# A change to a kernel

A Trainium2 kernel in raw Bass. Each change is traced through the code before it is run; then its result is given, and at the end why.

## The inputs

From the reference program:

~~~python
D_MODEL = 1024
BATCH = 1
SEQ = 256
DEPTH = 2
N_MIXERS = 2
N_RET_LAYERS = (DEPTH + 1) // 2
N_MLA_LAYERS = DEPTH // 2
MIX_WIDTH = D_MODEL
MEM_LEN = 256
MEM_HEADS = 4
MEM_HEAD_DIM = 64
MEM_WIDTH = MEM_HEADS * MEM_HEAD_DIM
TOK_WIDTH = MIX_WIDTH - MEM_WIDTH
RET_HEADS = 6
RET_DK = 128
RET_DV = TOK_WIDTH // RET_HEADS
RET_CHUNK = 128
RET_IN = 4 * TOK_WIDTH + MEM_WIDTH
MLA_HEADS = 6
MLA_NOPE = 64
MLA_ROPE = 32
MLA_DV = TOK_WIDTH // MLA_HEADS
MLA_Q_RANK = 256
MLA_KV_RANK = 128
MLA_IN = MLA_Q_RANK + MLA_KV_RANK + MLA_ROPE + MEM_WIDTH
MLA_SCALE = (MLA_NOPE + MLA_ROPE) ** -0.5
Q_BLOCK = 128
D_FF = 2816
FFN_RES_WEIGHT = 0.5
ROPE_THETA = 10000.0
NORM_EPS = 1e-6
MIX_WIDTH_2 = D_MODEL
ATTN_HEADS = 8
ATTN_HEAD_DIM = 64
ATTN_DIM = ATTN_HEADS * ATTN_HEAD_DIM
CONV_DIM = D_MODEL // 4
CONV_WIDTH = 3
POOL_WINDOWS = (2, 4, 8, 16)
N_POOL_GROUPS = len(POOL_WINDOWS)
POOL_DIM = D_MODEL // 4
POOL_GD = POOL_DIM // N_POOL_GROUPS
RMS_EPS = 1e-6
def setup_inputs(seed=0):
    out = dict(first_inputs(seed))
    for name, value in second_inputs(seed + 1).items():
        if name != "x":
            out[name + "_2"] = value
    return out
def setup_inputs(seed=0):
    import zlib
    import numpy as np
    out = dict(_drawn_inputs(seed))
    spreads = {}
    factors = {'mem_norm': 6.028,
     'ret_head_norm': 7.554,
     'mla_q_norm': 4.536,
     'mla_kv_norm': 3.075,
     'pool_scale_2': 3.431}
    for name, (base, spread) in spreads.items():
        noise = np.random.default_rng([zlib.crc32(name.encode()), seed]).standard_normal(out[name].shape)
        drawn = base * np.exp(spread * noise) if base else spread * noise
        out[name] = __import__('jax').numpy.asarray(drawn.astype(out[name].dtype))
    for name, factor in factors.items():
        out[name] = (out[name] * factor).astype(out[name].dtype)
    return out
~~~

## The kernel

This version passes the check below. Parts that the changes do not touch are left out, as marked.

~~~python
import math
from contextlib import ExitStack
import numpy as np
import concourse.bass as bass
from concourse import mybir
P = 128
S = 256
T = S // P
D = 1024
KD = D // P
FF = 2816
SLOT = 2048
SC = SLOT // KD
RING = 3
CHUNKS = FF // SC
# ... lines 16 to 18 left out
QKW = NOPE + ROPE
MH, MD = 4, 64
# ... lines 21 to 24 left out
N_MEM, N_FFN, N_RET, N_MLA, N_STICK, N_WO = 4, 3 * CHUNKS, 13, 5, 10, 4
SUBLAYERS = ("ffn", "ret", "ffn", "ffn", "mla", "ffn", "ffn", "stick", "ffn", "ffn", "stick", "ffn")
SLOTS_OF = {"ffn": N_FFN, "ret": N_RET + N_WO, "mla": N_MLA + N_WO, "stick": N_STICK + N_WO}
CONST = {}
# ... lines 29 to 46 left out
def constants():
# ... lines 48 to 59 left out
    diag = p < np.arange(P)[None, :]
# ... lines 61 to 70 left out
def build(nc, ins, out):
# ... lines 72 to 74 left out
    with ctx:
        sb = lambda name, shape, dt=f32: ctx.enter_context(nc.sbuf_tensor(name, shape, dt))
        ps = lambda name, n: ctx.enter_context(nc.psum_tensor(name, [P, n], f32))
        sem = lambda name: ctx.enter_context(nc.semaphore(name))
        raw = sb("raw", [P, RING, SLOT])
        w_hi = sb("w_hi", [P, RING, SLOT], f32r)
        w_lo = sb("w_lo", [P, RING, SLOT], f32r)
        x = sb("x", [P, T, D])
        xn = sb("xn", [P, T, D])
        h_both = sb("h_both", [P, KD, 2, S], f32r)
        h_hi, h_lo = h_both[:, :, 0, :], h_both[:, :, 1, :]
        m_hi = sb("m_hi", [P, KD, S], f32r)
        m_lo = sb("m_lo", [P, KD, S], f32r)
        act_hi, act_lo = m_hi[:, 0:2, :], m_lo[:, 0:2, :]
        junk = sb("junk", [P, D], mybir.dt.bfloat16)
        upd = sb("upd", [P, D])
        pre_gain = sb("pre_gain", [P, D])
        post_gain = sb("post_gain", [P, D])
        stat = sb("stat", [P, 32])
        row_scale = sb("row_scale", [P, S])
        row_diag = upd[:, 0:S].rearrange("p (a b) -> p a b", a=T)
        const = sb("const", [P, KEPT])
        minus_half = sb("minus_half", [P, 16])
        mk_T = sb("mk_T", [P, 2, 2, S])
        mv = sb("mv", [P, 2, 2, S])
# ... lines 100 to 105 left out
        cst = lambda name: const[:, CONST[name][0]:CONST[name][1]]
        ident = cst("ident")
# ... lines 108 to 131 left out
        mem_rows = af.take(T, D)
# ... lines 133 to 156 left out
        small = sb("small", [P, 2, 8])
        pool_w = sb("pool_w", [P, 2, P])
        c_gain = sb("c_gain", [P, QR + KVR])
        rope_sw = sb("rope_sw", [P, 2 * S])
        rope_t = sb("rope_t", [P, 2 * S])
        bn = sb("bn", [P, 2 * HEADS_R, 6])
# ... lines 163 to 169 stand in the diff
        down = [ps("down0", 1024), ps("down1", 1024)]
        gate_banks = ps("gate_banks", 1024)
        bank0, bank1 = up_banks[:, 0:512], up_banks[:, 512:1024]
        bank6, bank7 = gate_banks[:, 0:512], gate_banks[:, 512:1024]
        gate_parts = gate_banks[:, :].rearrange("p (a b c) -> p a b c", a=2, b=2)
        up_parts = up_banks[:, :].rearrange("p (a b c) -> p a b c", a=2, b=2)
        row_bank, turn_bank = down[0][:, 0:S], down[1][:, 0:512]
        gemm_bank = [bank0, bank1]
        mid = [down[0][:, 0:512], down[0][:, 512:1024], down[1][:, 0:512], down[1][:, 512:1024]]
# ... lines 179 to 182 left out
        raw_in = [sem(f"raw_in{r}") for r in range(RING)]
        hi_ready, lo_ready = sem("hi_ready"), sem("lo_ready")
        slot_done, first_half = sem("slot_done"), sem("first_half")
# ... lines 186 to 189 left out
        square, update = sem("square"), sem("update")
        post_ss, post_rs, x_new = sem("post_ss"), sem("post_rs"), sem("x_new")
        post_sq = sem("post_sq")
        diag_ready, row_mm, row_ready = sem("diag_ready"), sem("row_mm"), sem("row_ready")
        gate_side_out, gate_summed, up_side_out, up_out = (sem(n) for n in ("gate_side_out", "gate_summed", "up_side_out", "up_out"))
        gate_out, gate_scaled, trig_scaled = sem("gate_out"), sem("gate_scaled"), sem("trig_scaled")
        pre_ss, pre_rs, pre_xn = sem("pre_ss"), sem("pre_rs"), sem("pre_xn")
# ... lines 197 to 203 stand in the diff
        ang_ready, trig_ready, table_ready = sem("ang_ready"), sem("trig_ready"), sem("table_ready")
        expo_ready, decay_ready = sem("expo_ready"), sem("decay_ready")
        evac = sem("evac")
# ... lines 207 to 218 left out
        s_cs, s_min, s_exp, s_out, s_hi, s_lo = (sem(n) for n in ("s_cs", "s_min", "s_exp", "s_out", "s_hi", "s_lo"))
        conv_done, conv_hi, conv_lo = sem("conv_done"), sem("conv_hi"), sem("conv_lo")
# ... lines 221 to 227 stand in the diff
        for kind in SUBLAYERS:
            first_slot.append(n)
            n += SLOTS_OF[kind]
# ... lines 231 to 237 stand in the diff
            if value > 0:
                eng.wait_ge(s, value)
        def linker(eng, s):
            count = [0]
            def link(instruction):
                count[0] += 1
                instruction.then_inc(s, 1)
                eng.wait_ge(s, count[0])
# ... lines 246 to 249 left out
        def _(sp):
            def slot(n, src, width=SLOT, at=None):
                r = n % RING
                m = n if at is None else at
                if at is not None or n >= RING:
                    sp.wait_ge(lo_ready, m - RING + 1)
                dst = raw[:, r, 0:width]
                if len(src.shape) == 3:
                    dst = dst.rearrange("p (a b) -> p a b", a=src.shape[1])
# ... lines 259 to 278 stand in the diff
            slot(3, mem_w(3))
            def tables_in():
                sp.dma_start(const[:, 2 * P:KEPT], ins["const"][:, 2 * P:KEPT]).then_inc(const_in, 16)
                sp.dma_start(offsets, ins["const"][:, KEPT:N_CONST].rearrange("p (a b) -> p a b", a=2)).then_inc(small_in, 16)
                sp.dma_start(pos_row[:, :], ins["positions"][0, :].partition_broadcast(P)).then_inc(small_in, 16)
                sp.dma_start(pos_col[:, :], ins["positions"][0, :].rearrange("(t p) -> p t", p=P), allow_slow_non_contiguous=True).then_inc(small_in, 16)
                sp.dma_start(lgd[:, :], ins["ret_log_decay"].rearrange("a b c -> (a b c)").partition_broadcast(P)).then_inc(small_in, 16)
                sp.dma_start(hgain[:, :], ins["ret_head_norm"].rearrange("a b c -> (a b c)").partition_broadcast(P)).then_inc(small_in, 16)
                sp.dma_start(c_gain[:, 0:QR], ins["mla_q_norm"][0, :].partition_broadcast(P)).then_inc(small_in, 16)
                sp.dma_start(c_gain[:, QR:QR + KVR], ins["mla_kv_norm"][0, :].partition_broadcast(P)).then_inc(small_in, 16)
# ... lines 289 to 367 left out
        def _(pe):
            mm, tr = nc.tensor.matmul, nc.tensor.transpose
# ... lines 370 to 397 left out
            def gemm_rows_into(n, o, t, k_tiles, width, c0, n_cols, hi, lo):
                r = n % RING
                for i, k in enumerate(k_tiles):
                    c = i * width + c0
                    ts = slice(t * P, (t + 1) * P)
# ... lines 403 to 405 left out
                    last = mm(o, lo[:, k, ts], w_hi[:, r, c:c + n_cols], start=False, stop=end)
                return last
            def rows_of(n, bank, t, hi=h_hi, lo=h_lo):
                return gemm_rows_into(n, bank[:, t * S:(t + 1) * S], t, range(KD), SC, 0, SC, hi, lo)
            def gemm_rows(n, bank):
                take(n)
# ... lines 412 to 429 stand in the diff
                    last = mm(o, hi[:, k, ts], w_lo[:, (n + s) % RING, k * SC:(k + 1) * SC], start=False, stop=(k == KD - 1))
                return last
            def both_slots(w, n, k):
                r = sorted((n % RING, (n + 1) % RING))
                return w[:, r[0]:r[1] + 1:r[1] - r[0], k * SC:(k + 1) * SC]
            def high_both(n, bank, p, t, hi, lo):
                pe.wait_ge(hi_ready, n + 2)
                o, ts = bank[:, :].rearrange("p (a b) -> p a b", a=2), slice(t * P, (t + 1) * P)
                for a, done in ((hi, h_hi_done), (lo, h_lo_done)):
                    for k in range(KD):
                        if k % 4 == 0:
                            pe.wait_ge(done, 4 * p + 2 * t + k // 4 + 1)
                        mm(o, a[:, k, ts], both_slots(w_hi, n, k), start=(a is hi and k == 0), stop=False)
            def low_both(n, bank, t, hi, ks=range(KD)):
                o, ts = bank[:, :].rearrange("p (a b) -> p a b", a=2), slice(t * P, (t + 1) * P)
                for k in ks:
                    last = mm(o, hi[:, k, ts], both_slots(w_lo, n, k), start=False, stop=(k == KD - 1))
                return last
            def first_slots(p, n, banks, hi=h_hi, lo=h_lo, second=lambda: None):
# ... lines 449 to 464 stand in the diff
                    take(n)
                    if p == 1:
# ... lines 467 to 469 left out
                    low_both(n, banks[0], 0, hi, range(KD // 2))
# ... lines 471 to 473 left out
                    low_both(n, banks[0], 0, hi, range(KD // 2, 3 * KD // 4))
                    take(n + 1)
                    low_both(n, banks[0], 0, hi, range(3 * KD // 4, KD)).then_inc(first_half, 1)
                second()
# ... lines 478 to 487 stand in the diff
                for j in range(2):
                    for part, (a, w) in enumerate(((hi, w_hi), (hi, w_lo), (lo, w_hi))):
                        for c in halves:
                            last = mm(down[t][:, c * 512:(c + 1) * 512], a[:, k0 + j, ts],
                                      w[:, r, j * D + c * 512:j * D + (c + 1) * 512],
                                      start=(first and j == 0 and part == 0), stop=(end and j == 1 and part == 2))
                return last
            def gemm_down(n, k0, first, at=None, second=lambda: None):
# ... lines 496 to 500 left out
                last.then_inc(slot_done, 1)
            def down_tail(n, k0s, p, ready=lambda i: None):
                for t in range(T):
                    for i in range(TAIL - 1):
# ... lines 505 to 508 left out
                        if t == T - 1:
                            last.then_inc(slot_done, 1)
# ... lines 511 to 514 left out
                    for c in range(2):
                        last = down_of(n + i, k0s[i], t, m_hi, m_lo, False, True, (c,))
                        last.then_inc(*((slot_done, 1) if (t, c) == (T - 1, 1) else (down_done, 1)))
                        if (t, c) == (T - 1, 0) and p <= U:
# ... lines 519 to 527 stand in the diff
                wait(pe, a_exp, 2 * (a - 1))
                for t in range(T):
                    last = mm(banks[0][a % 2][:, t * S:(t + 1) * S], q[:, t * P:(t + 1) * P], k, start=True, stop=True)
                last.then_inc(a_scores, 1)
            def prob_turn(head, banks=early):
                a = head[0]
                pe.wait_ge(a_norm, a + 1)
                wait(pe, a_probT, a - 1)
                if banks is late:
                    wait(pe, a_lo, a - 1)
# ... lines 538 to 624 left out
            evacs = [0]
            def next_bank():
                e = evacs[0]
                evacs[0] += 1
                wait(pe, evac, e - 1)
                return gemm_bank[e % 2]
            def keep_warm(count):
                for i in range(count):
                    mm(bank1, h_lo[:, 0, 0:P], h_both[:, 0, :, :].rearrange("p a b -> p (a b)"), start=True, stop=True)
# ... lines 634 to 644 stand in the diff
            take(3)
            bank = next_bank()
            cols_of(3, bank, m_hi, m_lo, tiles=(0,))
            turn(1, 0)
            cols_of(3, bank, m_hi, m_lo, tiles=(1,)).then_inc(slot_done, 1)
            pe.wait_ge(evac, evacs[0] - 1)
            ffns, sticks = 0, 0
            for u, kind in enumerate(SUBLAYERS):
                b = first_slot[u]
# ... lines 654 to 660 stand in the diff
                        pe.wait_ge(act_lo_done, e + 1 + i)
                        gemm_down(n + 1, 0, False, at + 1)
                        pe.wait_ge(up_out, g1 + i)
# ... lines 664 to 683 left out
                    ffns += 1
                    continue
# ... lines 686 to 692 stand in the diff
                        bank = next_bank()
                        take(b + j)
                        for half in range(2):
# ... lines 696 to 699 left out
                            if half == 1:
                                last.then_inc(slot_done, 1)
                            at = (j, half)
                            if at == (4, 0):
                                pe.wait_ge(evac, N_MEM + 4)
# ... lines 705 to 712 left out
                elif kind == "mla":
                    first_slots(u + 1, b, [next_bank() for t in range(T)])
                    gemm_cols(b + 2, next_bank())
                    mem = list(mem_heads(1, MH))
# ... lines 717 to 751 left out
                    for i in range(6):
# ... lines 753 to 763 left out
                        src = q_nat if i < 3 else k_nat
# ... lines 765 to 776 left out
                else:
                    c0 = 4 * sticks
# ... lines 779 to 787 left out
                    def pair_sums(s):
# ... lines 789 to 791 left out
                        tri, ones = cst("tri"), cst("ones")
# ... lines 793 to 798 left out
                    def pair_out(s):
                        pe.wait_ge(s_exp, c0 + s + 1)
                        wait(pe, s_lo, c0 + s - 1)
                        bank = (bank6, bank7)[s % 2]
                        for g in range(2):
                            h = 2 * s + g
                            o = slice(64 * g, 64 * g + 64)
                            mm(bank[o, 0:S], s_v[:, 0, h * AD:(h + 1) * AD], z_a[:, g, 0:S], start=True, stop=False)
# ... lines 807 to 813 stand in the diff
                        if tile == 0:
                            take(b + j)
                        last = cols_of(b + j, bank, tiles=(tile,))
                        if tile == 1:
                            last.then_inc(slot_done, 1)
                    bank = next_bank()
                    half_slot(4, 0, bank)
                    pe.wait_ge(evac, evacs[0] - 1)
# ... lines 822 to 867 left out
                def stick_ready(i):
                    s, count = ((pool_lo, 2 * sticks), (conv_lo, sticks), (s_lo, 4 * sticks))[i]
# ... lines 870 to 880 left out
        def _(sc):
            act_fn = nc.scalar.activation
# ... lines 883 to 892 left out
            def junk_free():
                wait(sc, square, squares[0])
            squares = [0]
            def high(n, at=None, base=None, width=SLOT):
                m = n if at is None else at
                if at is None:
                    sc.wait_ge(raw_in[n % RING], 16 * (n // RING + 1))
                    wait(sc, slot_done, n - RING + 1)
                else:
                    i, n0 = base
                    sc.wait_ge(raw_in[n0 % RING], i * 16 + 16 * (n0 // RING + 1))
                    sc.wait_ge(slot_done, m - RING + 1)
                r = n % RING
# ... lines 906 to 911 stand in the diff
                else:
                    sc.wait_ge(x_new, 4 * (p - 2) + 2 * t + 2)
# ... lines 914 to 936 stand in the diff
                else:
                    sc.wait_ge(down_done, 3 * u + 2 * t + c + 1)
                half = 1.0 if u % 3 == 1 else 0.5
                parts = [stat[:, i + t:i + t + 1] for i in (10, 14)]
                junk_free()
                act_fn(junk[:, c * 512:(c + 1) * 512], down[t][:, c * 512:(c + 1) * 512], ACT.Square, scale=D ** -0.5 / half,
                       accum_out=parts[c]).then_inc(post_sq, 1)
                sc.wait_ge(post_sq, 4 * u + 2 * t + c + 1)
                if c == 0:
                    act_fn(parts[0], parts[0], ACT.Copy, bias=EPS / half ** 2).then_inc(square, 1)
# ... lines 947 to 949 left out
            def between(u):
# ... lines 951 to 966 left out
                pre_sum(u + 2, 1)
            evacs = [0]
            def copy_out(n, dst, func=ACT.Copy, scale=1.0, width=SC):
                sc.wait_ge(slot_done, n + 1)
                src = gemm_bank[evacs[0] % 2][:, :].rearrange("p (a b) -> p a b", a=2)[:, :, 0:width]
                act_fn(dst, src, func, scale=scale).then_inc(evac, 1)
# ... lines 973 to 984 stand in the diff
                sc.wait_ge(slot_done, n + 1)
                sc.wait_ge(pre_rs, 2 * (u + 1) + 2)
                src = gemm_bank[evacs[0] % 2][:, :].rearrange("p (a b) -> p a b", a=2)
                for dst, c0, c1 in dsts:
                    for t in range(T):
                        last = act_fn(dst[:, t, :], src[:, t, c0:c1], func, scale=scale_of(t))
                last.then_inc(evac, 1)
                evacs[0] += 1
            def head_high(head, banks=early):
                a, _, parts, k = head
                sc.wait_ge(a_out, a + 1)
                act_fn(m_hi[parts, k, :], banks[2][a % 2][parts, 0:S], ACT.Copy).then_inc(a_hi, 1)
            def head_exp(head, banks=early):
                a, scale, _, _ = head
                sc.wait_ge(a_max, a + 1)
                wait(sc, a_turned, a - 1)
                for t in range(T):
                    act_fn(prob[:, a % 2, t * S:(t + 1) * S], banks[0][a % 2][:, t * S:(t + 1) * S], ACT.Exp, bias=sm[:, a % 2, t, 1:2],
                           scale=scale_of(t) if scale is None else scale, accum_out=sm[:, a % 2, t, 2:3]).then_inc(a_exp, 1)
# ... lines 1004 to 1019 left out
            def mem_heads(a0):
                return [(a0 + h, None, slice(64 * (h % 2), 64 * (h % 2) + 64), 6 + h // 2) for h in range(MH)]
            def mem_step(heads, i):
                first, second = heads[0:2], heads[2:4]
                todo = {0: ((head_exp, first),), 2: ((prob_copy, first), (head_exp, second)), 4: ((head_high, first),),
                        5: ((prob_copy, second),), 7: ((head_high, second),)}
# ... lines 1026 to 1050 stand in the diff
                act_fn(trig[:, 0, :], ang[:, 3, :], ACT.Sin).then_inc(trig_ready, 1)
                act_fn(trig[:, 1, :], ang[:, 2, :], ACT.Sin).then_inc(trig_ready, 1)
            ffns, sticks = 0, 0
            for u, kind in enumerate(SUBLAYERS):
                b = first_slot[u]
                if kind == "ffn":
                    e, g0, g1 = CHUNKS * ffns, (CHUNKS - 1) * ffns, (CHUNKS - 2) * ffns
                    def side(parts, dst, s, n):
                        sc.wait_ge(slot_done, n)
                        act_fn(dst, parts[:, :, 1, :], ACT.Copy).then_inc(s, 1)
                    def silu(i):
                        sc.wait_ge(gate_out, g0 + i)
                        act_fn(silu_g, silu_g, ACT.Silu).then_inc(silu_done, 1)
# ... lines 1064 to 1105 left out
                else:
                    if kind == "ret":
                        mem = mem_heads(0)
# ... lines 1109 to 1148 left out
                    elif kind == "mla":
# ... lines 1150 to 1164 left out
                        mem = mem_heads(MH)
# ... lines 1166 to 1182 left out
                        def qk_copy(i):
                            sc.wait_ge(qk_turned, i + 1)
                            dst = (mq_T if i < 3 else mk2_T)[0:QKW, 2 * (i % 3):2 * (i % 3) + 2, :]
# ... lines 1186 to 1201 left out
                    else:
                        c0 = 4 * sticks
# ... lines 1204 to 1261 left out
        def _(ve):
            v = nc.vector
            link = linker(ve, dve_link)
            def low(n, at=None, width=SLOT):
                ve.wait_ge(hi_ready, (n if at is None else at) + 1)
                r = n % RING
                v.tensor_tensor(w_lo[:, r, 0:width], raw[:, r, 0:width], w_hi[:, r, 0:width].bitcast(f32), ALU.subtract).then_inc(lo_ready, 1)
            def low_of(n, c0, c1):
                ve.wait_ge(hi_ready, n + 1)
                r, h = n % RING, slice(c0, c1)
                return v.tensor_tensor(w_lo[:, r, h], raw[:, r, h], w_hi[:, r, h].bitcast(f32), ALU.subtract)
            def low_second_half(n):
                ve.wait_ge(hi_ready, n + 1)
                ve.wait_ge(low_begun, U_OF[n])
                r, h, q = n % RING, slice(SLOT // 2, 3 * SLOT // 4), slice(3 * SLOT // 4, SLOT)
# ... lines 1277 to 1301 stand in the diff
            def pre_low(p, t):
# ... lines 1303 to 1308 stand in the diff
            def post_gained(u, t, c):
                ve.wait_ge(post_in, 16 * (u + 1))
                ve.wait_ge(post_sq, 4 * u + 2 * t + c + 1)
                if t == 1:
                    ve.wait_ge(x_new, 4 * u + c + 1)
                h = slice(c * 512, (c + 1) * 512)
                v.tensor_tensor(upd[:, h], down[t][:, h], post_gain[:, h], ALU.mult).then_inc(update, 1)
            def post_add(u, t):
                ve.wait_ge(post_rs, 2 * u + t + 1)
                for c in range(2):
                    h = slice(c * 512, (c + 1) * 512)
                    ve.wait_ge(update, 4 * u + 2 * t + c + 1)
                    v.scalar_tensor_tensor(x[:, t, h], upd[:, h], stat[:, 12 + t:13 + t], x[:, t, h], ALU.mult, ALU.add).then_inc(x_new, 1)
# ... lines 1322 to 1349 left out
            def head_max(head, banks=early):
                a, scale, _, _ = head
# ... lines 1352 to 1404 left out
            def angles_end():
                a0, a1, a2, a3 = (ang[:, j, :] for j in range(4))
                pi = float(np.nextafter(np.float32(math.pi), np.float32(0)))
                link(v.tensor_scalar(a2, a2, -pi, pi, ALU.max, ALU.min))
# ... lines 1409 to 1433 stand in the diff
            for u, kind in enumerate(SUBLAYERS):
                b = first_slot[u]
                if kind == "ffn":
                    e, g0, g1 = CHUNKS * ffns, (CHUNKS - 1) * ffns, (CHUNKS - 2) * ffns
                    def gate(i):
# ... lines 1439 to 1443 left out
                        ve.wait_ge(row_ready, ROWS_BEFORE[u] + 1)
                        v.tensor_tensor(sums, sums, row_scale[:, :].unsqueeze(1).broadcast_to([P, 2, S]), ALU.mult).then_inc(gate_out, 1)
# ... lines 1446 to 1512 left out
                else:
                    if kind == "ret":
                        mem = mem_heads(0)
# ... lines 1516 to 1585 left out
                    elif kind == "mla":
# ... lines 1587 to 1612 left out
                        mem = mem_heads(MH)
# ... lines 1614 to 1648 left out
                    else:
                        c0 = 4 * sticks
# ... lines 1651 to 1653 left out
                        def slot_out(j):
# ... lines 1655 to 1658 left out
                            src = gemm_bank[(outs + j) % 2][:, :].rearrange("p (a b) -> p a b", a=2)
# ... lines 1660 to 1734 left out
        def _(gp):
# ... lines 1736 to 1738 left out
            def pre_root(p, t):
                gp.wait_ge(pre_ss, 2 * p + t + 1)
                g.tensor_tensor(stat[:, 4 + t:5 + t], stat[:, t:t + 1], half[:, 0:1], ALU.pow).then_inc(pre_rs, 1)
            def post_root(u, t):
                gp.wait_ge(post_ss, 2 * u + t + 1)
                g.tensor_tensor(stat[:, 12 + t:13 + t], stat[:, 8 + t:9 + t], half[:, 0:1], ALU.pow).then_inc(post_rs, 1)
            def load_gain(buf, s, src):
                gp.dma_start(buf[:, :], src.partition_broadcast(P)).then_inc(s, 16)
            def low_first_half(u):
                n = first_slot[u + 1] + 1
                gp.wait_ge(hi_ready, n + 1)
                gp.wait_ge(slot_done, n - RING + 1)
                r, h = n % RING, slice(0, SLOT // 2)
                g.tensor_tensor(w_lo[:, r, h], raw[:, r, h], w_hi[:, r, h].bitcast(f32), ALU.subtract).then_inc(low_begun, 1)
            def gain_row(u, i):
# ... lines 1754 to 1771 stand in the diff
            gp.wait_ge(const_in, 16)
            gp.wait_ge(small_in, SMALL_FIRST)
            for h in range(HEADS_R):
                e = decay[:, h, :]
                g.tensor_scalar(e, offsets[:, 0, :], lgd[:, h:h + 1], None, ALU.mult)
                link(g.tensor_scalar(rope_t[:, :], offsets[:, 1, :], lgd[:, HEADS_R + h:HEADS_R + h + 1], None, ALU.mult))
                last = g.tensor_tensor(e, e, rope_t[:, :], ALU.add)
# ... lines 1779 to 1785 stand in the diff
            g.tensor_scalar(trig[:, 1, 0:S], trig[:, 1, 0:S], cst("sign"), None, ALU.mult).then_inc(table_ready, 1)
            sticks = 0
            for u, kind in enumerate(SUBLAYERS):
                if kind == "ret":
                    for j in range(6):
                        gp.wait_ge(rope_swapped, j + 1)
                        gp.wait_ge(evac, N_MEM + 4 + j + 1)
                        gp.wait_ge(trig_scaled, 1)
                        link(g.tensor_tensor(rope_sw[:, :].rearrange("p (a b) -> p a b", a=2), rope_sw[:, :].rearrange("p (a b) -> p a b", a=2),
                                             trig[:, 1:2, 0:S].broadcast_to([P, 2, S]), ALU.mult))
                        gp.wait_ge(rope_cos, j + 1)
                        dst = (r_q if j < 3 else r_k)[:, 2 * (j % 3):2 * (j % 3) + 2, :]
# ... lines 1798 to 1812 left out
                elif kind == "stick":
# ... lines 1814 to 1816 left out
                    for i, w in enumerate(WINDOWS):
                        src, dst, sh = sums[i], sums[i + 1], w // 2
# ... lines 1819 to 1839 left out
def kernel(**inputs):
# ... lines 1841 to 1845 left out
    ins = {key[3:]: nc.dram_tensor(key, a.shape, mybir.dt.from_np(a.dtype), kind="ExternalInput").ap()
# ... lines 1847 to 1850 left out
~~~

## The check

Each version is built for the chip and then run in the instruction-level simulator with its race detector on. The run must end, and the outputs must be finite and agree with the reference within bounds. A version can fail by a data race, a semaphore race, a deadlock, NaN or inf, wrong values, a read of memory that it has not written, or a refusal by the build. The simulator fills memory that was never written with NaN and refuses most reads of bytes that still belong to an earlier tile.

## Change 1, to the kernel above

~~~diff
--- before.py
+++ after.py
@@ -163,7 +163,8 @@
         mean_var = sb("mean_var", [P, 2 * HEADS_R, 2])
         r_rs = sb("r_rs", [P, 2 * HEADS_R])
         sm = sb("sm", [P, 2, 2, 4])
-        gain_ones = upd[0:1, 0:P]
+        mem_gain = sb("mem_gain", [KD, P])
+        mem_gain_col = sb("mem_gain_col", [P, KD])
         c_hi, c_lo = h_hi[:, 0:3, :], h_lo[:, 0:3, :]
         hgain = sb("hgain", [P, TOK])
         up_banks = ps("up_banks", 1024)
@@ -197,7 +198,9 @@
         turned, h_hi_done, h_lo_done = sem("turned"), sem("h_hi_done"), sem("h_lo_done")
         const_in, x_in, small_in = sem("const_in"), sem("x_in"), sem("small_in")
         ident_in, mem_in = sem("ident_in"), [sem("mem_in0"), sem("mem_in1")]
-        w0_half_in, w0_half_hi, w0_half_lo, half_set = sem("w0_half_in"), sem("w0_half_hi"), sem("w0_half_lo"), sem("half_set")
+        mem_half_in = sem("mem_half_in")
+        half_in, half_hi = [sem("w0_half_in"), sem("w1_half_in")], [sem("w0_half_hi"), sem("w1_half_hi")]
+        w0_half_lo, half_set = sem("w0_half_lo"), sem("half_set")
         pre_in, post_in = sem("pre_in"), sem("post_in")
         out_done = sem("out_done")
         dve_link, pool_link, act_link = sem("dve_link"), sem("pool_link"), sem("act_link")
@@ -221,7 +224,7 @@
         pool_d, pool_mm, pool_hi, pool_lo = sem("pool_d"), sem("pool_mm"), sem("pool_hi"), sem("pool_lo")
         pool_w_zero = sem("pool_w_zero")
         warm_set = sem("warm_set")
-        mem_gain_in, mem_gain_mm = sem("mem_gain_in"), sem("mem_gain_mm")
+        mem_gain_in, mem_gain_mm, mem_gain_out = sem("mem_gain_in"), sem("mem_gain_mm"), sem("mem_gain_out")
         low_begun, low_mid = sem("low_begun"), sem("low_mid")
         block = ctx.enter_context(nc.Block())
         first_slot, n = [], N_MEM
@@ -231,7 +234,7 @@
         N_SLOTS = n
         U = len(SUBLAYERS)
         U_OF = {first_slot[u + 1] + 1: u + 1 for u in range(U - 1)}
-        ROWS_BEFORE = [sum(k != "mla" for k in SUBLAYERS[:u]) for u in range(U)]
+        ROWS_BEFORE = [1 + sum(k != "mla" for k in SUBLAYERS[:u]) for u in range(U)]
         def side_of(n, s):
             return s if n % RING < (n + 1) % RING else 1 - s
         def wait(eng, s, value):
@@ -259,20 +262,23 @@
                 sp.dma_start(dst, src).then_inc(raw_in[r], 16)
             def mem_w(j):
                 return cols(ins["mem_w_kv"][j % 2], SC if j < 2 else 0, SC)
-            def mem_in_of(t):
-                sp.dma_start(mem_rows[:, t, :], ins["mem"][0, t * P:(t + 1) * P, :]).then_inc(mem_in[t], 16)
-            def first_half_slot(c):
-                src = mem_w(0)[:, 4 * c:4 * c + 4, :]
-                dst = raw[:, 0, c * SLOT // 2:(c + 1) * SLOT // 2].rearrange("p (a b) -> p a b", a=4)
-                sp.dma_start(dst, src).then_inc((w0_half_in, raw_in[0])[c], 16)
-            sp.dma_start(post_gain[0:1, :], ins["mem_norm"][0:D].unsqueeze(0)).then_inc(mem_gain_in, 16)
-            mem_in_of(0)
+            def mem_half(c):
+                h = slice(c * 512, (c + 1) * 512)
+                sp.dma_start(mem_rows[:, 0, h], ins["mem"][0, 0:P, h]).then_inc((mem_half_in, mem_in[0])[c], 16)
+            def slot_half(j, c):
+                src = mem_w(j)[:, 4 * c:4 * c + 4, :]
+                dst = raw[:, j, c * SLOT // 2:(c + 1) * SLOT // 2].rearrange("p (a b) -> p a b", a=4)
+                sp.dma_start(dst, src).then_inc((half_in[j], raw_in[j])[c], 16)
+            mem_half(0)
+            sp.dma_start(mem_gain[:, :], ins["mem_norm"].rearrange("(k p) -> k p", p=P)).then_inc(mem_gain_in, 16)
             sp.dma_start(const[:, 0:2 * P], ins["const"][:, 0:2 * P]).then_inc(ident_in, 16)
-            mem_in_of(1)
+            mem_half(1)
             for c in range(2):
-                first_half_slot(c)
-            for j in range(1, 3):
-                slot(j, mem_w(j))
+                slot_half(0, c)
+            sp.dma_start(mem_rows[:, 1, :], ins["mem"][0, P:S, :]).then_inc(mem_in[1], 16)
+            for c in range(2):
+                slot_half(1, c)
+            slot(2, mem_w(2))
             for t in range(T):
                 sp.dma_start(x[:, t, :], ins["x"][0, t * P:(t + 1) * P, :]).then_inc(x_in, 16)
             sp.wait_ge(w0_half_lo, 1)
@@ -412,18 +418,14 @@
                 for t in range(T):
                     last = rows_of(n, bank, t)
                 last.then_inc(slot_done, 1)
-            def high_passes(n, s, bank, p, t, hi, lo):
+            def high_passes(n, s, bank, t):
                 o, ts = bank[:, side_of(n, s) * SC:(side_of(n, s) + 1) * SC], slice(t * P, (t + 1) * P)
-                for k in range(KD):
-                    if n + s == 0 and k == 0:
-                        pe.wait_ge(w0_half_hi, 1)
-                    elif k == (4 if n + s == 0 else 0):
-                        pe.wait_ge(hi_ready, n + s + 1)
-                    w = w_hi[:, (n + s) % RING, k * SC:(k + 1) * SC]
-                    if k % 4 == 0:
-                        pe.wait_ge(h_lo_done, 4 * p + 2 * t + k // 4 + 1)
-                    mm(o, hi[:, k, ts], w, start=(k == 0), stop=False)
-                    mm(o, lo[:, k, ts], w, start=False, stop=False)
+                for a, done in ((m_hi, h_hi_done), (m_lo, h_lo_done)):
+                    for k in range(KD):
+                        if k % 4 == 0:
+                            pe.wait_ge(done, 2 * t + k // 4 + 1)
+                            pe.wait_ge(*((half_hi[s], 1) if k == 0 else (hi_ready, n + s + 1)))
+                        mm(o, a[:, k, ts], w_hi[:, (n + s) % RING, k * SC:(k + 1) * SC], start=(a is m_hi and k == 0), stop=False)
             def low_pass(n, s, bank, t, hi, ks=range(KD)):
                 o, ts = bank[:, side_of(n, s) * SC:(side_of(n, s) + 1) * SC], slice(t * P, (t + 1) * P)
                 for k in ks:
@@ -449,16 +451,20 @@
                 if p == 0:
                     turn(p, 0)
                     keep_warm(WARM[2])
-                    high_passes(n, 0, banks[0], p, 0, hi, lo)
-                    turn(p, 1)
-                    for c in range(2):
-                        pe.wait_ge(*((w0_half_lo, 1) if c == 0 else (lo_ready, 1)))
-                        low_pass(n, 0, banks[0], 0, hi, range(c * KD // 2, (c + 1) * KD // 2))
-                    high_passes(n, 1, banks[0], p, 0, hi, lo)
-                    high_both(n, banks[1], p, 1, hi, lo)
+                    for t in range(T):
+                        high_passes(n, 0, banks[t], t)
+                        if t == 0:
+                            turn(p, 1)
+                        for c in range(2):
+                            pe.wait_ge(*((w0_half_lo, 1) if c == 0 else (lo_ready, 1)))
+                            last = low_pass(n, 0, banks[t], t, hi, range(c * KD // 2, (c + 1) * KD // 2))
+                    last.then_inc(slot_done, 1)
+                    for t in range(T):
+                        high_passes(n, 1, banks[t], t)
                     take(n + 1)
                     low_pass(n, 1, banks[0], 0, hi).then_inc(first_half, 1)
-                    low_both(n, banks[1], 1, hi).then_inc(slot_done, 2)
+                    spread_scale(0, mid[2], 1)
+                    low_pass(n, 1, banks[1], 1, hi).then_inc(slot_done, 1)
                     return
                 else:
                     high_both(n, banks[0], p, 0, hi, lo)
@@ -478,10 +484,10 @@
                 high_both(n, banks[1], p, 1, hi, lo)
                 take(n + 1)
                 low_both(n, banks[1], 1, hi).then_inc(slot_done, 2)
-            def spread_scale(u):
-                pe.wait_ge(diag_ready, ROWS_BEFORE[u] + 1)
+            def spread_scale(p, bank, count):
+                pe.wait_ge(diag_ready, count)
                 for t in range(T):
-                    last = mm(row_bank[:, t * P:(t + 1) * P], cst("ones"), row_diag[:, t, :], start=True, stop=True)
+                    last = mm(bank[:, t * P:(t + 1) * P], cst("ones"), row_diag[:, t, :], start=True, stop=True)
                 last.then_inc(row_mm, 1)
             def down_of(n, k0, t, hi, lo, first, end, halves=range(2)):
                 r, ts = n % RING, slice(t * P, (t + 1) * P)
@@ -519,9 +525,14 @@
                             turn(p, 0)
             def turn(p, t):
                 for c in range(2):
-                    pe.wait_ge(pre_xn, 4 * p + 2 * t + c + 1)
+                    if p:
+                        pe.wait_ge(pre_xn, 4 * (p - 1) + 2 * t + c + 1)
+                    else:
+                        pe.wait_ge((mem_half_in if (t, c) == (0, 0) else mem_in[t]), 16)
+                        wait(pe, h_lo_done, 2 * (t - 1) + c + 1)
+                    src = xn if p else mem_rows
                     for k in range(4):
-                        last = tr((bank6, bank7)[c][:, k * P:(k + 1) * P], xn[:, t, (4 * c + k) * P:(4 * c + k + 1) * P], ident)
+                        last = tr((bank6, bank7)[c][:, k * P:(k + 1) * P], src[:, t, (4 * c + k) * P:(4 * c + k + 1) * P], ident)
                     last.then_inc(turned, 1)
             def scores(head, banks=early):
                 a, q, k, _, _ = head
@@ -634,11 +645,9 @@
             pe.wait_ge(warm_set, 1)
             keep_warm(WARM[0])
             pe.wait_ge(mem_gain_in, 16)
-            for c in range(2):
-                last = mm(down[0][:, c * 512:(c + 1) * 512], gain_ones[0:1, :], post_gain[0:1, c * 512:(c + 1) * 512], start=True, stop=True)
-            last.then_inc(mem_gain_mm, 1)
+            pe.wait_ge(ident_in, 16)
+            tr(mid[0][:, 0:KD], mem_gain[:, :], ident[0:KD, 0:KD]).then_inc(mem_gain_mm, 1)
             keep_warm(WARM[1])
-            pe.wait_ge(ident_in, 16)
             first_slots(0, 0, [next_bank() for t in range(T)], m_hi, m_lo)
             take(2)
             cols_of(2, next_bank(), m_hi, m_lo).then_inc(slot_done, 1)
@@ -654,7 +663,7 @@
                 if kind == "ffn":
                     e, g0, g1 = CHUNKS * ffns, (CHUNKS - 1) * ffns, (CHUNKS - 2) * ffns
                     first_slots(u + 1, b, gemm_bank, second=lambda: pe.wait_ge(evac, evacs[0]))
-                    spread_scale(u)
+                    spread_scale(u + 1, row_bank, ROWS_BEFORE[u] + 1)
                     def chunk(n, i, at=None):
                         pe.wait_ge(gate_out, g0 + i)
                         gemm_pair(n, gate_banks, at)
@@ -686,7 +695,7 @@
                 if kind == "ret":
                     mem = list(mem_heads(0, 0))
                     first_slots(u + 1, b, [next_bank() for t in range(T)])
-                    spread_scale(u)
+                    spread_scale(u + 1, row_bank, ROWS_BEFORE[u] + 1)
                     for j in range(2, N_RET):
                         if 6 <= j < 12:
                             pe.wait_ge(rope_cos, j - 5)
@@ -807,7 +816,7 @@
                             last = mm(bank[o, P:S], s_v[:, 1, h * AD:(h + 1) * AD], z_a[:, g, S:CAUSAL], start=False, stop=True)
                         last.then_inc(s_out, 1)
                     first_slots(u + 1, b, [next_bank() for t in range(T)])
-                    spread_scale(u)
+                    spread_scale(u + 1, row_bank, ROWS_BEFORE[u] + 1)
                     for j in (2, 3):
                         gemm_cols(b + j, next_bank())
                     def half_slot(j, tile, bank):
@@ -906,6 +915,8 @@
                 act_fn(w_hi[:, r, 0:width], raw[:, r, 0:width], ACT.Copy).then_inc(hi_ready, 1)
             def pre_sum(p, t):
                 if p == 0:
+                    if t == 0:
+                        sc.wait_ge(mem_half_in, 16)
                     sc.wait_ge(mem_in[t], 16)
                 elif p == 1:
                     sc.wait_ge(x_in, 16 * T)
@@ -914,23 +925,30 @@
                 square_sum((mem_rows if p == 0 else x)[:, t, :], stat[:, t:t + 1], pre_ss, D ** -0.5, EPS)
             def scale_of(t):
                 return stat[:, 4 + t:5 + t]
-            def row_copy():
+            def row_copy(bank=None):
                 rows[0] += 1
                 sc.wait_ge(row_mm, rows[0])
-                act_fn(row_scale[:, :], row_bank, ACT.Copy).then_inc(row_ready, 1)
+                if rows[0] == 2:
+                    sc.wait_ge(evac, N_MEM)
+                act_fn(row_scale[:, :], row_bank if bank is None else bank[:, 0:S], ACT.Copy).then_inc(row_ready, 1)
             rows = [0]
             def pre_high_half(p, t, c):
-                dst = m_hi if p == 0 else h_hi
                 sc.wait_ge(turned, 4 * p + 2 * t + c + 1)
-                act_fn(dst[:, 4 * c:4 * c + 4, t * P:(t + 1) * P],
+                if p == 0:
+                    for k in range(4 * c, 4 * c + 4):
+                        last = act_fn(m_hi[:, k, t * P:(t + 1) * P], (bank6, bank7)[c][:, (k % 4) * P:(k % 4 + 1) * P], ACT.Copy,
+                                      scale=mem_gain_col[:, k:k + 1])
+                    last.then_inc(h_hi_done, 1)
+                    return
+                act_fn(h_hi[:, 4 * c:4 * c + 4, t * P:(t + 1) * P],
                        (bank6, bank7)[c][:, :].rearrange("p (k t) -> p k t", k=4), ACT.Copy).then_inc(h_hi_done, 1)
             def pre_high(p, t):
                 for c in range(2):
                     pre_high_half(p, t, c)
-            def first_high(c):
-                sc.wait_ge((w0_half_in, raw_in[0])[c], 16)
+            def first_high(j, c):
+                sc.wait_ge((half_in[j], raw_in[j])[c], 16)
                 h = slice(c * SLOT // 2, (c + 1) * SLOT // 2)
-                act_fn(w_hi[:, 0, h], raw[:, 0, h], ACT.Copy).then_inc((w0_half_hi, hi_ready)[c], 1)
+                act_fn(w_hi[:, j, h], raw[:, j, h], ACT.Copy).then_inc((half_hi[j], hi_ready)[c], 1)
             def post_half(u, t, c):
                 if (t, c) == (T - 1, 1):
                     sc.wait_ge(slot_done, first_slot[u] + SLOTS_OF[SUBLAYERS[u]])
@@ -973,12 +991,11 @@
                 evacs[0] += 1
             def first_out(t, n, p, dsts):
                 sc.wait_ge(*((first_half, p + 1) if t == 0 else (slot_done, n + 2)))
-                if p:
-                    sc.wait_ge(pre_rs, 2 * p + t + 1)
+                sc.wait_ge(pre_rs, 2 * p + t + 1)
                 bank = gemm_bank[evacs[0] % 2]
                 for dst, s, c0, c1 in dsts:
                     at = side_of(n, s) * SC
-                    last = act_fn(dst, bank[:, at + c0:at + c1], ACT.Copy, scale=scale_of(t) if p else 1.0)
+                    last = act_fn(dst, bank[:, at + c0:at + c1], ACT.Copy, scale=scale_of(t))
                 last.then_inc(evac, 1)
                 evacs[0] += 1
             def rows_out(n, u, dsts, func=ACT.Copy):
@@ -1026,25 +1043,30 @@
                 for step, pair in todo.get(i, ()):
                     for head in pair:
                         step(head)
-            for t in range(T):
-                pre_sum(0, t)
+            sc.wait_ge(mem_gain_mm, 1)
+            act_fn(mem_gain_col[:, :], mid[0][:, 0:KD], ACT.Copy).then_inc(mem_gain_out, 1)
+            sc.wait_ge(mem_gain_out, 1)
             for c in range(2):
                 pre_high_half(0, 0, c)
-                first_high(c)
-            high(1)
+            for c in range(2):
+                first_high(0, c)
+            pre_sum(0, 0)
             pre_high(0, 1)
+            for c in range(2):
+                first_high(1, c)
+            pre_sum(0, 1)
             high(2)
-            for n in range(N_MEM):
-                if n == 3:
-                    pre_high(1, 0)
-                if n < 2:
-                    first_out(n, 0, 0, [(mv[:, s, n, :], s, 0, SC) for s in range(2)])
-                else:
-                    copy_out(n, mk_T[:, n % 2, :, :])
+            for n in range(2):
+                if n == 1:
+                    row_copy(mid[2])
+                first_out(n, 0, 0, [(mv[:, s, n, :], s, 0, SC) for s in range(2)])
                 high(n + 3)
-                if n == 0:
-                    for t in range(T):
-                        pre_sum(1, t)
+            for t in range(T):
+                pre_sum(1, t)
+            evacs[0] += 2
+            pre_high(1, 0)
+            high(5)
+            high(6)
             pre_high(1, 1)
             def tables():
                 sc.wait_ge(ang_ready, 1)
@@ -1277,25 +1299,19 @@
                 v.tensor_tensor(w_lo[:, r, h], raw[:, r, h], w_hi[:, r, h].bitcast(f32), ALU.subtract).then_inc(low_mid, 1)
                 v.tensor_tensor(w_lo[:, r, q], raw[:, r, q], w_hi[:, r, q].bitcast(f32), ALU.subtract).then_inc(lo_ready, 1)
             def pre_scale(p, t):
-                if p:
-                    ve.wait_ge(pre_in, 16 * p)
-                else:
-                    ve.wait_ge(mem_gain_mm, 1)
-                if p == 0:
-                    ve.wait_ge(pre_rs, 2 * p + t + 1)
+                ve.wait_ge(pre_in, 16 * p)
                 if p == 1:
                     ve.wait_ge(x_in, 16 * T)
                 for c in range(2):
                     h = slice(c * 512, (c + 1) * 512)
-                    wait(ve, turned, 4 * (p - 1) + 2 * t + c + 1)
-                    if p == 0:
-                        last = v.scalar_tensor_tensor(xn[:, t, h], mem_rows[:, t, h], stat[:, 4 + t:5 + t], down[0][:, h], ALU.mult, ALU.mult)
-                    else:
-                        wait(ve, x_new, 4 * (p - 2) + 2 * t + c + 1)
-                        last = v.tensor_tensor(xn[:, t, h], x[:, t, h], pre_gain[:, h], ALU.mult)
-                    last.then_inc(pre_xn, 1)
+                    if p > 1:
+                        ve.wait_ge(turned, 4 * (p - 1) + 2 * t + c + 1)
+                        ve.wait_ge(x_new, 4 * (p - 2) + 2 * t + c + 1)
+                    v.tensor_tensor(xn[:, t, h], x[:, t, h], pre_gain[:, h], ALU.mult).then_inc(pre_xn, 1)
             def diag(u):
                 ve.wait_ge(pre_rs, 2 * (u + 1) + 2)
+                if u == 0:
+                    ve.wait_ge(row_mm, 1)
                 for t in range(T):
                     last = v.tensor_scalar(row_diag[:, t, :], ident, stat[:, 4 + t:5 + t], None, ALU.mult)
                 last.then_inc(diag_ready, 1)
@@ -1303,6 +1319,13 @@
                 hi, lo = (m_hi, m_lo) if p == 0 else (h_hi, h_lo)
                 for c in range(2):
                     ve.wait_ge(h_hi_done, 4 * p + 2 * t + c + 1)
+                    if p == 0:
+                        for k in range(4 * c, 4 * c + 4):
+                            sl = (slice(None), k, slice(t * P, (t + 1) * P))
+                            last = v.scalar_tensor_tensor(lo[sl], (bank6, bank7)[c][:, (k % 4) * P:(k % 4 + 1) * P], mem_gain_col[:, k:k + 1],
+                                                          hi[sl].bitcast(f32), ALU.mult, ALU.subtract)
+                        last.then_inc(h_lo_done, 1)
+                        continue
                     sl = (slice(None), slice(4 * c, 4 * c + 4), slice(t * P, (t + 1) * P))
                     v.tensor_tensor(lo[sl], (bank6, bank7)[c][:, :].rearrange("p (k t) -> p k t", k=4),
                                     hi[sl].bitcast(f32), ALU.subtract).then_inc(h_lo_done, 1)
@@ -1409,25 +1432,31 @@
                 link(v.tensor_scalar(a1, a2, -1.0, None, ALU.mult))
                 link(v.tensor_tensor(a1, a1, a2, ALU.max))
                 v.tensor_scalar(a3, a1, -1.0, math.pi / 2, ALU.mult, ALU.add).then_inc(ang_ready, 1)
-            v.memset(gain_ones[:, :], 1.0)
             v.memset(h_both[:, 0, :, :].bitcast(f32), 0.0).then_inc(warm_set, 1)
-            for t in range(T):
-                pre_scale(0, t)
+            ve.wait_ge(mem_gain_out, 1)
             pre_low(0, 0)
             ve.wait_ge(hi_ready, 1)
             h = slice(SLOT // 2, SLOT)
             v.tensor_tensor(w_lo[:, 0, h], raw[:, 0, h], w_hi[:, 0, h].bitcast(f32), ALU.subtract).then_inc(lo_ready, 1)
             pre_low(0, 1)
+            ve.wait_ge(ident_in, 16)
             low(1)
+            diag(-1)
             low(2)
             low(3)
             for t in range(T):
                 pre_scale(1, t)
-            low(4)
-            low(5)
-            for t in range(T):
-                pre_low(1, t)
-            ve.wait_ge(ident_in, 16)
+            ve.wait_ge(row_ready, 1)
+            for n in (2, 3):
+                ve.wait_ge(evac, n)
+                ve.wait_ge(slot_done, n + 1)
+                v.tensor_tensor(mk_T[:, n % 2, :, :], gemm_bank[n % 2].rearrange("p (a b) -> p a b", a=2),
+                                row_scale[:, :].unsqueeze(1).broadcast_to([P, 2, S]), ALU.mult).then_inc(evac, 1)
+                if n == 2:
+                    low(4)
+                    low(5)
+                    pre_low(1, 0)
+            pre_low(1, 1)
             diag(0)
             low(6)
             ffns, sticks = 0, 0
@@ -1754,18 +1783,18 @@
                 l, f = u // 3, u % 3
                 return ins["norm_gains"][l, 2 * f + i, :] if l < 2 else ins["norm_g_2"][l - 2, 2 * f + i, :]
             def load_pre_gain(p):
-                wait(gp, pre_xn, 4 * p)
+                wait(gp, pre_xn, 4 * (p - 1))
                 load_gain(pre_gain, pre_in, gain_row(p - 1, 0))
             def load_post_gain(u):
                 wait(gp, x_new, 4 * u)
                 load_gain(post_gain, post_in, gain_row(u, 1))
             g.memset(half[:, :], -0.5).then_inc(half_set, 1)
             gp.wait_ge(half_set, 1)
+            gp.wait_ge(half_hi[0], 1)
+            h = slice(0, SLOT // 2)
+            g.tensor_tensor(w_lo[:, 0, h], raw[:, 0, h], w_hi[:, 0, h].bitcast(f32), ALU.subtract).then_inc(w0_half_lo, 1)
             for t in range(T):
                 pre_root(0, t)
-            gp.wait_ge(w0_half_hi, 1)
-            h = slice(0, SLOT // 2)
-            g.tensor_tensor(w_lo[:, 0, h], raw[:, 0, h], w_hi[:, 0, h].bitcast(f32), ALU.subtract).then_inc(w0_half_lo, 1)
             load_gain(pre_gain, pre_in, gain_row(0, 0))
             for t in range(T):
                 pre_root(1, t)
@@ -1779,7 +1808,6 @@
                 last.then_inc(expo_ready, 1)
                 gp.wait_ge(expo_ready, h + 1)
             g.memset(pool_w[:, :, :], 0.0).then_inc(pool_w_zero, 1)
-            gp.wait_ge(pre_xn, 4)
             load_post_gain(0)
             load_pre_gain(2)
             gp.wait_ge(trig_ready, 2)
~~~

### Trace

1. Hunks in order.
 - 163: `gain_ones` goes; `mem_gain` [8,128] and `mem_gain_col` [128,8] arrive.
 - 197, 221: semaphores `mem_half_in`, `half_in`, `half_hi`, `mem_gain_out`.
 - 231: `ROWS_BEFORE` gains 1.
 - 259: tile 0 of `mem_rows` and slots 0 and 1 load in halves.
 - 412, 449: `high_passes` split into a hi loop and a lo loop; the p=0 order in `first_slots` changes.
 - 478, 654, 686, 807: `spread_scale(p, bank, count)`.
 - 519: `turn` reads `mem_rows` for p=0; `pre_xn` counts shift by 4.
 - 634: the gain is transposed into `mid[0]`.
 - 906–1026: ScalarE applies the gain during evacuation and the row scale afterwards; `evacs[0] += 2`.
 - 1277–1409: VectorE counterparts, `diag(-1)`, two `mk_T` evacuations.
 - 1754, 1779: Pool order; one `pre_xn` wait removed.

2. Gain column. PE waits `mem_gain_in` 16 and `ident_in` 16, then transposes [8,128] with `ident[0:KD, 0:KD]` into [128,8] of `mid[0]`. ScalarE waits `mem_gain_mm` 1, copies to `mem_gain_col`, increments `mem_gain_out` and waits for it itself; VectorE waits for it too. Both readers are covered. `mid[0]` shares a bank with `row_bank`, next written after `diag_ready` 2, which VectorE issues much later than that wait.

3. `turn(0, t)`. For (0,0): `mem_half_in`; (0,1): `mem_in[0]`; t=1: `mem_in[1]`, plus `h_lo_done` 1 for bank6 and 2 for bank7. Does a rewrite of bank6 meet a reader? ScalarE reads after `turned`, VectorE after `h_hi_done` on the last of four activations, and PE rewrites after the last of four VectorE ops increments `h_lo_done`. ScalarE and VectorE queues are strict FIFO, so the last increment covers the earlier three, and each bank is never shared.

4. Operands. `scalar_tensor_tensor` has one PSUM tensor, one SBUF tensor and a [P,1] scalar; the PSUM page of the Trainium skill forbids only two tensor inputs from PSUM. The result is gain·x − hi. ScalarE computes the same product before rounding to `f32r`, so lo is the proper residue.

5. `high_passes`, s=0, t=0: `h_hi_done` 1 with `half_hi[0]` 1, at k=4 `h_hi_done` 2 and `hi_ready` 1; the lo loop waits `h_lo_done` 1 and 2. For t=1 the counts are 3 and 4. For s=1: `half_hi[1]` and `hi_ready` 2. ScalarE issues `first_high(0,·)`, `first_high(1,·)`, then `high(2)`, so `hi_ready` 1, 2, 3 match slots 0, 1, 2. Does `start` for slot 1 destroy slot 0 in the same bank? Slot 0's group, low pass included, is finished by then; `first_mm` clears bits and not data, and slot 1 writes the other 256 columns. The values survive.

6. `slot_done` rises by 1 after slot 0 and by 1 after slot 1. `high(3)` waits `slot_done` 1: both t of slot 0 have been read from `w_hi` and `w_lo`. `low(3)` follows through `hi_ready` 4. Slot 3's DMA waits `lo_ready` 1 and `w0_half_lo` 1, so both halves of `raw[0]` are consumed. Slot 1's second half signals `raw_in[1]`, keeping `high(4)` at 32.

7. Row scale. Pool: `half_hi[0]`, slot-0 low half, then `pre_root(0,t)` on `pre_ss` 1, 2. VectorE `diag(-1)` waits `pre_rs` 2, then `diag_ready` 1; PE `spread_scale(0, mid[2], 1)` gives `row_mm` 1; ScalarE `row_copy(mid[2])` gives `row_ready` 1. PE has `ident_in`, which covers const columns 0 to 2P; whether `ones` lies there is in a left-out line, though the earlier `spread_scale(0)` ran behind `diag(0)`, whose only visible const wait was `ident_in`.

8. Is `stat[:, 4+t]` overwritten early? `pre_root(1,t)` waits `pre_ss` 3 and 4, from `pre_sum(1,t)`, issued by ScalarE after both `first_out` calls and after `row_copy`, which itself needed `diag(-1)`. Every p=0 reader is earlier. `row_diag` is rewritten by `diag(0)` only after `ve.wait_ge(row_mm, 1)`. `row_scale` is rewritten only after `evac` 4, following both `mk_T` multiplies.

9. `evac`. ScalarE's `first_out` gives 1 and 2. VectorE n=2 waits `evac` 2 and `slot_done` 3, reads bank0, gives 3; n=3 waits 3 and `slot_done` 4, reads bank1, gives 4. The two engines' increments are chained. PE takes bank0 with `evac` 1 and bank1 with 2; the ffn reuses bank0 after `evac` 3, and `second` waits 4. ScalarE's parity index is kept by `evacs[0] += 2`. `mk_T` columns are tokens, so the broadcast row scale is the right axis; `mv` rows are tokens and use `scale_of(t)`.

10. Circular waits? VectorE: `low(1)`, `diag(-1)`, `low(2)`, `low(3)`, `pre_scale(1,·)`, `row_ready`. `low(3)` needs `high(3)`, which follows `first_out(0)`, which needs `first_half`; PE reaches that with `lo_ready` 2. `row_copy` needs only `diag(-1)`, already issued. `low(4)` needs `high(4)`, after `first_out(1)`. `low(5)` needs `high(5)`, after `pre_high(1,0)`, which needs `turned` 5 and 6, from PE after `take(3)` and `pre_xn` 2. PE's p=1 `high_both` needs `hi_ready` 6 and `h_lo_done` 6, from `pre_low(1,0)` inside the n=2 trip. `high(6)` needs `slot_done` 4, before first_slots(1). `pre_high(1,1)` and `pre_low(1,1)` follow. No cycle shows.

11. Later counts. `turn(1,·)` waits `pre_xn` 1 to 4; `pre_scale(2)` waits `turned` 5 to 8; `load_pre_gain(2)` waits `pre_xn` 4, the completed p=1 set. The removed Pool wait protected the old gain row in `post_gain`, which no longer lives there. The ffn at u=0 waits `diag_ready` 2 and, in `gate`, `row_ready` 2, agreeing with the extra row.

12. `mid[2]` reuse: the ffn's writes there follow PE's wait for `evac` 3, which VectorE raises only after `row_ready` 1, from the first `row_copy`. Closed by that chain of waits.

13. `mem_rows = af.take(T, D)` may share an arena. Its last readers are now PE `turn(0,1)` and ScalarE `pre_sum(0,1)`, the latter after `first_high(1,·)`, so `lo_ready` 1 no longer implies that they ended. Whether a table DMA reuses those bytes on such a wait is in left-out lines; it remains the main unknown. The added space is 544 bytes per partition; the total cannot be formed.

14. Weighing: no fault is established in the printed lines. The riskiest new access is VectorE's read of `row_scale` for `mk_T` against the second `row_copy`, closed by `sc.wait_ge(evac, N_MEM)`; the arena lifetime of `mem_rows` is the residual doubt, and would appear as a data race. The forecast is a pass.

Verdict before the run: it passes the check (chance of passing: 77 in 100).

### Result

The version passed the check. It also gave the right result on a Trainium2 chip.

## Why change 1 passed

A near version failed with a semaphore race:

~~~text
SemaphoreRace: DVE (I-8968) increments semaphore 161:evac from 2 to 3 and is not ordered after PE (I-873)'s wait for it >= 2, which can be met by Activation (I-7133) (incremented it to 2) and also by this update: on hardware the wait may pass after either.
~~~

From that version to this one:

~~~diff
--- before.py
+++ after.py
@@ -1449,4 +1449,5 @@
             ve.wait_ge(row_ready, 1)
             for n in (2, 3):
+                ve.wait_ge(evac, n)
                 ve.wait_ge(slot_done, n + 1)
                 v.tensor_tensor(mk_T[:, n % 2, :, :], gemm_bank[n % 2].rearrange("p (a b) -> p a b", a=2),
@@ -1790,5 +1791,4 @@
             g.memset(half[:, :], -0.5).then_inc(half_set, 1)
             gp.wait_ge(half_set, 1)
-            load_gain(pre_gain, pre_in, gain_row(0, 0))
             gp.wait_ge(half_hi[0], 1)
             h = slice(0, SLOT // 2)
@@ -1796,4 +1796,5 @@
             for t in range(T):
                 pre_root(0, t)
+            load_gain(pre_gain, pre_in, gain_row(0, 0))
             for t in range(T):
                 pre_root(1, t)
~~~

The weakest place is `evac`, whose first four increments now come from two engines. ScalarE's two `first_out` calls take it to 1 and 2, and VectorE's two `mk_T` multiplies take it to 3 and 4. PE's `next_bank()` reads it as a bank count: for slot 3 it waits for 2 before rewriting `bank1`, which `first_out(1)` reads.

A semaphore value does not say who raised it. VectorE's other two waits before the n=2 multiply leave the gap open. `row_ready` 1 comes from `row_copy(mid[2])`, issued before `first_out(1)`. `slot_done` 3 comes from slot 2, which needs only `evac` 1. VectorE could then raise `evac` from 1 to 2 and release PE into `bank1` while `first_out(1)` still reads it.

`ve.wait_ge(evac, n)` forbids that: at n=2 VectorE follows ScalarE's second increment. The near version lacked the line; the other difference, the place of Pool's `load_gain(pre_gain, ...)`, does not touch `evac`. Its message names the VectorE update from 2 to 3 as able to meet PE's wait for 2, which Activation should meet; in the printed lines slot 3's `next_bank()` is the only PE wait for 2. The rule comes from the message. In the earlier kernel the first four increments came from one in-order ScalarE stream, since `copy_out` did the `mk_T` evacuations. This version passed the simulator and gave the right result on a chip; no chip run of the near version is shown.

The trace in hindsight. The forecast was right. Step 9 decided it: it lists `evac` 1 and 2 from ScalarE, "VectorE n=2 waits `evac` 2", and PE's waits of 1 and 2, and concludes that the increments are chained. It does not say what would happen without that wait, and step 14 ranks the `row_scale` rewrite as riskiest instead. Steps 7 and 13 rest on left-out lines, for the columns of `ones` and the arena under `mem_rows`. The pass shows no race or unwritten read reported at either place in the simulated run.

To carry over. When part of a series of increments on one semaphore moves to a second engine, check that each new increment is ordered after the previous engine's increments that a wait counts, or after that wait itself, since a third engine's wait can otherwise be met early by the wrong writer.
